# A change to a kernel

A Trainium2 kernel in raw Bass. Each change is traced through the code before it is run; then its result is given, and at the end why.

## The inputs

From the reference program:

~~~python
D_MODEL = 1024
BATCH = 1
SEQ = 256
DEPTH = 2
MEM_LEN = 256
N_EVEN = (DEPTH + 1) // 2
N_ODD = DEPTH // 2
MIX_WIDTH = D_MODEL
A_WIDTH = MIX_WIDTH // 2
A_CONV = 3
B_WIDTH = MIX_WIDTH - A_WIDTH
POOL_WINDOWS = (2, 4, 8, 16)
B_GROUP = B_WIDTH // len(POOL_WINDOWS)
IN_COLS = 3 * A_WIDTH + B_WIDTH
C_CONV = 31
XATTN_HEADS = 4
XATTN_HEAD_DIM = D_MODEL // XATTN_HEADS
D_FF = ((8 * D_MODEL // 3 + 255) // 256) * 256
N_EXPERTS = 8
TOP_K = 2
D_FF_EXPERT = 7 * D_MODEL // 2
EPS = 1e-6
DEPTH_2 = 1
CHUNK = 64
Q_BLOCK = 128
MEM_HEADS = 4
MEM_DIM = D_MODEL // MEM_HEADS
FOX_DIM = 64
FOX_W = D_MODEL // 4
FOX_HEADS = FOX_W // FOX_DIM
DIFF_QK_DIM = 32
DIFF_V_DIM = 2 * DIFF_QK_DIM
DIFF_W = D_MODEL // 4
DIFF_HEADS = DIFF_W // DIFF_V_DIM
HGRN_DIM = 128
HGRN_W = D_MODEL - FOX_W - DIFF_W
HGRN_HEADS = HGRN_W // HGRN_DIM
MIX_W = FOX_W + DIFF_W + HGRN_W
IN_SIZES = (FOX_W, FOX_W, FOX_W, FOX_HEADS, DIFF_W, DIFF_W, DIFF_W, HGRN_W, HGRN_W, HGRN_W, HGRN_W)
def setup_inputs(seed=0):
    out = dict(first_inputs(seed))
    for name, value in second_inputs(seed + 1).items():
        if name != "x":
            out[name + "_2"] = value
    return out
def setup_inputs(seed=0):
    import zlib
    import numpy as np
    out = dict(_drawn_inputs(seed))
    spreads = {}
    factors = {'xa_norm': 5.349,
     'lam_q2_2': 4.048,
     'lam_k2_2': 6.62,
     'diff_norm_g_2': 10.045,
     'hgrn_norm_g_2': 8.0,
     'fox_fb_2': 3.204,
     'lam_q1_2': 5.918,
     'lam_k1_2': 2.672}
    for name, (base, spread) in spreads.items():
        noise = np.random.default_rng([zlib.crc32(name.encode()), seed]).standard_normal(out[name].shape)
        drawn = base * np.exp(spread * noise) if base else spread * noise
        out[name] = jnp.asarray(drawn.astype(out[name].dtype))
    for name, factor in factors.items():
        out[name] = (out[name] * factor).astype(out[name].dtype)
    return out
~~~

## The kernel

This version passes the check below. Parts that the changes do not touch are left out, as marked.

~~~python
from contextlib import ExitStack
import numpy as np
import concourse.bass as bass
from concourse import mybir
F32 = mybir.dt.float32
F32R = mybir.dt.float32r
I32 = mybir.dt.int32
ALU = mybir.AluOpType
ACT = mybir.ActivationFunctionType
X = mybir.AxisListType.X
P = 128
T = 256
HALVES = T // P
D = 1024
KC = D // P
PANEL = 512
# ... lines 17 to 20 left out
EPS, LN_EPS = 1e-6, 1e-5
# ... lines 22 to 27 left out
UPTO = 99
# ... lines 29 to 66 left out
CONSTANTS, RESIDENT = constant_table()
VECTORS = [("ev_norm_mix", 8), ("ev_conv_a", 12), ("ev_pool_scale", 4), ("ev_norm_ffn", 8), ("od_norm_mix", 8),
# ... lines 69 to 73 left out
VEC_TILES = -(-sum(r for _, r in VECTORS) // P)
VEC_ROWS = sum(r for _, r in VECTORS)
VEC_LOADS = sum((VEC_AT[n] + r - 1) // P - VEC_AT[n] // P + 1 for n, r in VECTORS)
UNITS = []
UNIT = {}
# ... lines 79 to 105 stand in the diff
_unit("hq", "w_in_2", 1540, 512, True, "x")
_unit("fv", "w_in_2", 512, 260, False, "x")
_unit("dv", "w_in_2", 1284, 256, False, "x")
_unit("hf", "w_in_2", 2052, 512, False, "x")
_unit("hi", "w_in_2", 2564, 512, False, "x")
# ... lines 111 to 117 stand in the diff
    2: dict(groups=4, members=4, chunks=1, slots=6, experts=16),
}
# ... lines 120 to 128 left out
def program(nc, ins, const_in, out):
    ctx = ExitStack()
    with ctx:
        def sb(name, shape, dt=F32):
            return ctx.enter_context(nc.sbuf_tensor(name, shape, dt))
        sems = {}
        def S(name):
            if name not in sems:
                sems[name] = ctx.enter_context(nc.semaphore(name))
            return sems[name]
# ... lines 139 to 146 left out
        H = sb("H", [P, HALVES, D])
        XS = sb("XS", [P, HALVES, D])
        XT = sb("XT", [P, KC, T])
        work = sb("work", [P, 12 * 1024])
        brow = sb("brow", [P, 2, D])
# ... lines 152 to 154 left out
        ps = ctx.enter_context(nc.psum_tensor("ps", [P, 8, 512], F32))
# ... lines 156 to 160 left out
        def w_(off, *shape):
            n = int(np.prod(shape))
            v = work[:, off:off + n]
            if len(shape) == 2:
                return v.rearrange("p (a b) -> p a b", b=shape[1])
            if len(shape) == 3:
                return v.rearrange("p (a b c) -> p a b c", b=shape[1], c=shape[2])
            return v
# ... lines 169 to 177 left out
        def vec(name, r=0):
            a = VEC_AT[name] + r
            return cols[:, a:a + 1]
        IDENT, ONES = c_("ident"), c_("ones")
        prob = {n: w_(8192 if n in (3, 4) else 0, 2, 4, T) for n in range(1, 6)}
        ssq, var, std, rstd = sm(2), sm(2), sm(2), sm(2)
# ... lines 184 to 209 left out
        IOM = big_small[:, 552:568]
        PAIRW = big_small[:, 568:574].rearrange("p (k a) -> p k a", a=2)
# ... lines 212 to 220 stand in the diff
        panels = []
        unit_panel, ffn_panel = {}, {}
        for u in range(len(UNITS) + 1):
# ... lines 224 to 236 left out
            weight, layer, c0, n, columns, _ = UNITS[u]
# ... lines 238 to 254 left out
        class Steps:
            def __init__(self, eng, sem, base=0):
                self.eng, self.sem, self.base, self.n = eng, sem, base, 0
            def __call__(self, ins):
                self.n += 1
                ins.then_inc(self.sem, 1)
# ... lines 261 to 265 left out
        def _(sync):
            def load(i, wait):
                pieces, sem, value = panels[i]
# ... lines 269 to 277 left out
            def experts(k, source):
                c = MOES[k]
                slots, halves = c["slots"], stream(c)
                sync.sem_inc(moe_sem(k, "split"), slots)
                def group(g, turn):
                    for j, (kind, chunk, half) in enumerate(halves):
                        sync.wait_ge(moe_sem(k, "split"), turn * len(halves) + (j + 1))
# ... lines 285 to 290 left out
                turns = sync.value_load(count[0:1, k - 1:k], min_val=c["groups"], max_val=2 * c["groups"])
                with sync.If(turns > c["groups"]):
                    with sync.Fori(0, c["groups"]) as g:
                        group(g, g + c["groups"])
                with sync.Else():
# ... lines 296 to 302 stand in the diff
            if UPTO < 6:
                return
# ... lines 305 to 328 left out
            experts(2, second_mixture)
# ... lines 330 to 336 stand in the diff
                    v.rearrange("a k (r q) -> (a k r) q", q=P)
                at, done = VEC_AT[name], 0
                while done < rows:
                    t, r = divmod(at + done, P)
                    n = min(rows - done, P - r)
                    pool.dma_start(vrows[r:r + n, t, :], flat[done:done + n, :]).then_inc(S("vectors_loaded"), 16)
# ... lines 343 to 349 stand in the diff
            for dst, src in ((rbias, ins["router_b_2"]), (foxb, ins["fox_fb_2"][0]), (dgain, ins["diff_norm_g_2"][0]),
                             (hgain, ins["hgrn_norm_g_2"][0]), (lam4[:, 0, :], ins["lam_q1_2"][0]),
# ... lines 352 to 377 stand in the diff
            if UPTO >= 8:
                a = CONST_COLS["causal"][0]
                row(0, const_in[:, a:a + D])
                pool.wait_ge(S("fox_scored"), 1)
                pool.dma_start(XT[:, :, :].rearrange("p k t -> p (k t)")[:, 0:a - RESIDENT], const_in[:, RESIDENT:a])\
                    .then_inc(S("levels_loaded"), 16)
# ... lines 384 to 390 stand in the diff
            pool.wait_ge(S("h_final"), 1)
            pool.dma_start(out[0].rearrange("(a p) d -> p a d", p=P), H[:, :, :]).then_inc(S("out_stored"), 16)
            pool.wait_ge(S("out_stored"), 16)
        @block.tensor
        def _(pe):
            mm = nc.tensor.matmul
            seen = {"turn": 0}
            def project(name):
                u = UNIT[name]
                _, _, _, n, columns, src = UNITS[u]
# ... lines 401 to 416 left out
            def turn(src, ready, n):
                pe.wait_ge(S(ready), n)
                if seen["turn"]:
                    pe.wait_ge(S("columns_by_act"), seen["turn"])
                    pe.wait_ge(S("columns_by_vector"), seen["turn"])
                seen["turn"] += 1
                for kc in range(KC):
                    for tc in range(HALVES):
                        o = kc % 2 * T + tc * P
                        last = nc.tensor.transpose(ps[:, 4 + kc // 2, o:o + P], src[:, tc, kc * P:(kc + 1) * P], IDENT)
                last.then_inc(S("turned"), 1)
            def columns_ready():
                pe.wait_ge(S("columns_by_act"), seen["turn"])
                pe.wait_ge(S("columns_by_vector"), seen["turn"])
            def turn_probabilities(n):
                pe.wait_ge(S("probs_ready"), n)
                pr = prob[n]
                for h in range(4):
                    for mc in range(2):
                        for tc in range(2):
                            j = h * 2 + mc
                            last = nc.tensor.transpose(ps[:, 4 + j // 2, j % 2 * T + tc * P:j % 2 * T + (tc + 1) * P],
                                                       pr[:, tc, h, mc * P:(mc + 1) * P], IDENT)
# ... lines 440 to 459 stand in the diff
                    for h in range(4):
                        j = tc * 4 + h
                        for c in range(2):
# ... lines 463 to 469 stand in the diff
                                  PT[:, f // 2 * 2 + mc, :], start=(mc == 0), stop=(mc == 1))
                last.then_inc(S("attended"), 1)
                k = "ABC".index(tag) + 1
                pe.wait_ge(S("attended_by_act"), k)
                pe.wait_ge(S("attended_by_vector"), k)
                for j in range(2):
                    project(f"{tag}o{j}")
            pe.wait_ge(S("vectors_loaded"), 16 * VEC_LOADS)
# ... lines 478 to 494 stand in the diff
            pe.wait_ge(S("mixed_by_vector"), 1)
            for j in range(2):
# ... lines 497 to 503 stand in the diff
            columns_ready()
# ... lines 505 to 539 left out
            turn(XS, "xs_ready", 5)
            columns_ready()
# ... lines 542 to 548 stand in the diff
            last.then_inc(S("feature_sums"), 1)
            pe.wait_ge(S("squared"), 1)
            for kc in range(KC):
                last = mm(ps[:, 5, 0:T], ONES, SQ[:, kc, :], start=(kc == 0), stop=(kc == KC - 1))
            last.then_inc(S("feature_sums"), 1)
            pe.wait_ge(S("conformed"), 1)
            for j in range(2):
# ... lines 556 to 562 stand in the diff
                turn(src, ready, value)
                columns_ready()
# ... lines 565 to 578 left out
                mm(ps[:, 5, 16:16 + G], ONES, SEL[:, 1, 0:G], start=False, stop=True).then_inc(S("ranks_ready"), 1)
            def experts(k, x):
                c = MOES[k]
                M, NS, C, halves = c["members"], c["slots"], c["members"] * c["chunks"], stream(c)
                N = len(halves)
                PR, PT, Y, HID = w_(0, 2, P), w_(256, 2, P), w_(512, D), w_(1536, 4, P)
                def gather(turn):
                    pe.wait_ge(moe_sem(k, "picked"), turn + 1)
# ... lines 587 to 602 left out
                pe.sem_inc(moe_sem(k, "read"), SPLITS)
# ... lines 604 to 607 left out
                turns = pe.value_load(count[0:1, k - 1:k], min_val=c["groups"], max_val=2 * c["groups"])
                with pe.Fori(0, turns) as it:
                    pe.wait_ge(moe_sem(k, "gathered_split"), it + 1)
                    def turn_hidden(ch):
                        pe.wait_ge(moe_sem(k, "gated"), it * C + (ch + 2))
# ... lines 613 to 615 left out
                    for j, (kind, ch, half) in enumerate(halves):
                        pe.wait_ge(moe_sem(k, "split"), it * N + (j + 1 + NS))
                        wh, wl = w_high[:, j % SPLITS, :], w_low[:, j % SPLITS, :]
                        if kind == "down":
                            if half == 0:
                                if ch == C - 1:
                                    gather(it + 1)
                                pe.wait_ge(moe_sem(k, "hidden_split"), it * C + (ch + 1))
# ... lines 624 to 666 left out
            PT = w_(10240, KC, T)
# ... lines 668 to 758 left out
            turn(XS, "xs_ready", 9)
            columns_ready()
            for j in range(2):
# ... lines 762 to 768 stand in the diff
            experts(2, H)
        @block.scalar
        def _(act):
# ... lines 772 to 790 stand in the diff
                act.wait_ge(S("turned"), n_["turn"])
                for kc in range(4):
                    src = ps[:, 4 + kc // 2, kc % 2 * T:kc % 2 * T + T]
                    if gain is None:
                        last = A(dst[:, kc, :], src, ACT.Copy)
                    else:
                        last = A(dst[:, kc, :], src, ACT.Copy, scale=vec(gain[0], gain[1] + kc))
                last.then_inc(S("columns_by_act"), 1)
            def take(name, dst, func=ACT.Copy, **kw):
                u = UNIT[name]
                unit_ready(act, u)
                A(dst, PAIRS[u % 2], func, **kw).then_inc(S(f"unit_read{u % 2}"), 1)
            def take_columns(name, dst):
                u = UNIT[name]
                unit_ready(act, u)
                A(dst, PAIRS[u % 2].rearrange("p a (b t) -> p (a b) t", t=T), ACT.Copy).then_inc(S(f"unit_read{u % 2}"), 1)
            def softmax(n, scale, dst, src_sbuf=None):
                act.wait_ge(S("softmax_bias"), n)
                for j in range(8):
                    src = ps[:, 4 + j // 2, j % 2 * T:j % 2 * T + T] if src_sbuf is None else src_sbuf[:, j // 4, j % 4, :]
                    last = A(dst[:, j // 4, j % 4, :], src, ACT.Exp, bias=nbias[:, j:j + 1], scale=scale,
                             accum_out=den[:, j:j + 1])
                last.then_inc(S("exponentials"), 1)
# ... lines 814 to 839 stand in the diff
            rms(H, "x_loaded", 16)
# ... lines 841 to 854 stand in the diff
            columns(XT, ("ev_norm_ffn", 0))
            for f in range(FFN_TURNS):
# ... lines 857 to 859 left out
                A(w_(2048 + 512 * (f % 2), 512), PAIRS[f % 2][:, 0, :], ACT.Silu).then_inc(S("ffn_silu"), 1)
# ... lines 861 to 864 left out
            for j in range(2):
                u = UNIT[f"gate{j}"]
                unit_ready(act, u)
                if j:
# ... lines 869 to 885 stand in the diff
                c = MOES[k]
                NS, C, halves = c["slots"], c["members"] * c["chunks"], stream(c)
                N = len(halves)
                Y, SG = w_(512, D), w_(2048, PANEL)
                uses = {q: sum(1 for j in range(N) if j % NS == q) for q in range(NS)}
                def gathered_high(turn):
                    act.wait_ge(moe_sem(k, "gathered"), turn + 1)
                    if gain:
                        for kc in range(KC):
                            last = A(x_high[:, kc, :], ps[:, 5 + kc // 4, kc % 4 * P:kc % 4 * P + P], ACT.Copy,
                                     scale=vec(gain, kc))
# ... lines 897 to 902 left out
                turns = act.value_load(count[0:1, k - 1:k], min_val=c["groups"], max_val=2 * c["groups"])
                with act.Fori(0, turns) as it:
                    def silu(ch):
                        act.wait_ge(moe_sem(k, "read"), it * N + (chunk_at(ch) + 2 + SPLITS))
                        A(SG, ps[:, 0, :], ACT.Silu).then_inc(moe_sem(k, "silu"), 1)
                    def hidden_high(ch):
                        act.wait_ge(moe_sem(k, "hidden_turned"), it * C + (ch + 1))
                        A(h_high[:, :, :], ps[:, 4, :].rearrange("p (k t) -> p k t", t=P), ACT.Copy)\
                            .then_inc(moe_sem(k, "hidden_high"), 1)
                    for j in range(N):
# ... lines 913 to 919 left out
                        A(w_high[:, j % SPLITS, :], ring[:, j % NS, :], ACT.Copy).then_inc(moe_sem(k, "high"), 1)
# ... lines 921 to 923 left out
                    A(Y[:, 0:512], ps[:, 2, :], ACT.Copy).then_inc(moe_sem(k, "outputs_by_act"), 1)
# ... lines 925 to 939 left out
            A(w_(2048, 4, T), PAIRS[u % 2].rearrange("p a (b t) -> p (a b) t", t=T), ACT.Silu).then_inc(S(f"unit_read{u % 2}"), 1)
# ... lines 941 to 945 left out
            A(ffa, ffa, ACT.Ln, bias=1.0).then_inc(S("fox_log1p"), 1)
# ... lines 947 to 950 left out
            A(HFA, HFA, ACT.Ln, bias=1.0).then_inc(S("forget_log1p"), 1)
            A(KR, HFZ, ACT.Sigmoid, scale=-1.0).then_inc(S("recurrent_keys"), 1)
# ... lines 953 to 955 left out
            A(w_(6144, 2, 512), PAIRS[u % 2], ACT.Silu).then_inc(S(f"unit_read{u % 2}"), 1)
            act.wait_ge(S("keys_turned"), 1)
            A(w_(3072, 4, T), ps[:, 4:6, :].rearrange("p a (b t) -> p (a b) t", t=T), ACT.Copy).then_inc(S("keys_columns"), 1)
            PR, PT = w_(8192, 2, 4, T), w_(10240, KC, T)
# ... lines 960 to 965 left out
            for lv in range(8):
# ... lines 967 to 970 left out
                    act.wait_ge(S("diff_done"), 1)
                A(w_(8192, 4, T), ps[:, 4:6, :].rearrange("p a (b t) -> p (a b) t", t=T), ACT.Exp).then_inc(S("level_exp"), 1)
            root(src=dss, dst=dstd)
            columns(XT, None)
# ... lines 975 to 981 stand in the diff
            columns(XT, None)
            act.wait_ge(S("logits_ready"), 2)
            A(LG, ps[:, 4, 0:32].rearrange("p (a e) -> p a e", e=16), ACT.Sigmoid).then_inc(S("router_scores"), 1)
# ... lines 985 to 987 left out
        def _(dve):
            V = nc.vector
            step = Steps(dve, S("vector_step"))
            n_ = {"sq": 0, "rt": 0, "xs": 0, "turn": 0, "b0": 0, "b1": 0}
            MUL, ADD, SUB = ALU.mult, ALU.add, ALU.subtract
# ... lines 993 to 996 left out
            def rms(src, dst, eps):
                n_["sq"] += 1
                dve.wait_ge(S("squares_summed"), n_["sq"])
                V.tensor_scalar(var, ssq, 1.0 / D, eps, MUL, ADD).then_inc(S("variance_ready"), 1)
                rsqrt()
                for tc in range(2):
                    last = V.tensor_scalar(dst[:, tc, :], src[:, tc, :], rstd[:, tc:tc + 1], None, MUL)
                last.then_inc(S("xs_ready"), 1)
            def columns(dst, gain):
                n_["turn"] += 1
                dve.wait_ge(S("turned"), n_["turn"])
                for kc in range(4, 8):
                    src = ps[:, 4 + kc // 2, kc % 2 * T:kc % 2 * T + T]
                    if gain is None:
                        last = V.tensor_copy(dst[:, kc, :], src)
                    else:
                        last = V.tensor_scalar(dst[:, kc, :], src, vec(gain[0], gain[1] + kc), None, MUL)
                last.then_inc(S("columns_by_vector"), 1)
            def take(name, dst):
                u = UNIT[name]
                unit_ready(dve, u)
                V.tensor_copy(dst, PAIRS[u % 2]).then_inc(S(f"unit_read{u % 2}"), 1)
            def take_columns(name, dst):
                u = UNIT[name]
                unit_ready(dve, u)
                V.tensor_copy(dst, PAIRS[u % 2].rearrange("p a (b t) -> p (a b) t", t=T)).then_inc(S(f"unit_read{u % 2}"), 1)
            def add_unit(name, j, scale=None, signal=None):
# ... lines 1024 to 1026 left out
                if scale is None:
                    ins = V.tensor_tensor(h, h, PAIRS[u % 2], ADD)
                else:
                    ins = V.scalar_tensor_tensor(h, h, scale, PAIRS[u % 2], MUL, ADD)
                ins.then_inc(S(f"unit_read{u % 2}"), 1)
# ... lines 1032 to 1035 left out
            def use_row(b, last):
                last.then_inc(S(f"brow{b}_used"), 1)
                dve.wait_ge(S(f"brow{b}_used"), n_[f"b{b}"])
            def row(b):
                n_[f"b{b}"] += 1
                dve.wait_ge(S(f"brow{b}_loaded"), 16 * n_[f"b{b}"])
                return brow[:, b, :]
            def layer_norm(signal):
                step(V.tensor_reduce(mean, H[:, :, :], X, ADD))
                step(V.tensor_scalar(mean, mean, 1.0 / D, None, MUL))
                for tc in range(2):
                    last = V.tensor_scalar(H[:, tc, :], H[:, tc, :], mean[:, tc:tc + 1], None, SUB)
                step(last)
                for tc in range(2):
                    last = V.tensor_tensor_reduce(out=XS[:, tc, :], in0=H[:, tc, :], in1=H[:, tc, :], scale=1.0, scalar=0.0,
                                                  op0=MUL, op1=ADD, accum_out=ssq[:, tc:tc + 1])
                step(last)
                V.tensor_scalar(var, ssq, 1.0 / D, LN_EPS, MUL, ADD).then_inc(S("variance_ready"), 1)
                rsqrt()
                g = row(gain_row[0])
                for tc in range(2):
                    last = V.scalar_tensor_tensor(H[:, tc, :], H[:, tc, :], rstd[:, tc:tc + 1], g, MUL, MUL)
# ... lines 1058 to 1062 left out
                dve.sem_inc(S(signal), 1)
            gain_row = [0]
            def scores_max(n, src, scale, out_n):
                step(V.tensor_reduce(mx, src, X, ALU.max))
                V.tensor_scalar(nbias, mx, -scale, None, MUL).then_inc(S("softmax_bias"), 1)
# ... lines 1068 to 1070 left out
                flat = probs.rearrange("p a h t -> p (a h) t")
                return V.tensor_tensor(flat, flat, rden.rearrange("p (a b) -> p a b", b=1).broadcast_to([P, 8, T]), MUL)
# ... lines 1073 to 1099 stand in the diff
            dve.wait_ge(S("x_loaded"), 16)
# ... lines 1101 to 1107 stand in the diff
            unit_ready(dve, u)
            dve.wait_ge(S(f"unit_read{UNIT['in_h'] % 2}"), 1)
            V.tensor_tensor(AP_[:, :, 1:257], w_(0, 4, T), PAIRS[u % 2].rearrange("p a (b t) -> p (a b) t", t=T), MUL)\
                .then_inc(S(f"unit_read{u % 2}"), 1)
# ... lines 1112 to 1118 stand in the diff
                    wv = vec("ev_conv_a", 4 * k + b)
                    if k == 0:
                        last = V.tensor_scalar(CT[:, b, :], AP_[:, b, 0:T], wv, None, MUL)
                    else:
# ... lines 1123 to 1129 stand in the diff
                    n = 272 - 2 * size
                    step(V.tensor_tensor(nxt[:, 0:n], cur[:, 0:n], cur[:, size:size + n], ADD))
                    cur, nxt, size = nxt, (SB_ if nxt is SA else SA), size * 2
# ... lines 1133 to 1136 left out
            dve.sem_inc(S("pooled"), 1)
            dve.wait_ge(S("mixed_by_act"), 1)
            dve.wait_ge(S("mixed_by_vector"), 1)
# ... lines 1140 to 1151 stand in the diff
                return
            rms(H, XS, EPS)
            columns(XT, ("ev_norm_ffn", 0))
# ... lines 1155 to 1164 left out
            if UPTO < 4:
                dve.sem_inc(S("h_final"), 1)
# ... lines 1167 to 1174 stand in the diff
                unit_ready(dve, u)
                dve.wait_ge(S(f"unit_read{ug % 2}"), ug // 2 + 1)
# ... lines 1177 to 1186 stand in the diff
                    if k == 0:
                        last = V.tensor_scalar(CO[:, kc, :], HC[:, kc, 0:T], wv, vec("od_dw_b", kc), MUL, ADD)
# ... lines 1189 to 1191 left out
            dve.sem_inc(S("convolved"), 1)
# ... lines 1193 to 1196 left out
            V.tensor_tensor(SQ, CO, CO, MUL).then_inc(S("squared"), 1)
            dve.wait_ge(S("feature_sums"), 2)
            V.tensor_scalar(VAR, ps[:, 5, 0:T], 1.0 / D, EPS, MUL, ADD).then_inc(S("variance_ready"), 1)
            rsqrt(RST, STD)
            V.tensor_tensor(CO, CO, rep(RST), MUL).then_inc(S("standard"), 1)
            b = row(0)
            use_row(0, V.tensor_tensor(H[:, :, :], H[:, :, :], b.rearrange("p (a n) -> p a n", a=1).broadcast_to([P, 2, D]), ADD))
# ... lines 1204 to 1215 stand in the diff
                return
            def first_best(values, a, n, best, pick, tmp):
# ... lines 1218 to 1226 left out
            def ranks(k):
                c = MOES[k]
                G, M = c["groups"], c["members"]
# ... lines 1230 to 1240 left out
            def experts(k, dst, gain):
                c = MOES[k]
                M, C, halves = c["members"], c["members"] * c["chunks"], stream(c)
                N, NS = len(halves), c["slots"]
                PR, PT, Y, HID, SG = w_(0, 2, P), w_(256, 2, P), w_(512, D), w_(1536, PANEL), w_(2048, PANEL)
# ... lines 1246 to 1251 left out
                def gathered_low(turn):
                    dve.wait_ge(moe_sem(k, "gathered_high"), turn + 1)
# ... lines 1254 to 1261 left out
                def picks_ready(turn):
                    dve.wait_ge(moe_sem(k, "picks_turned"), turn + 1)
                    V.tensor_copy(PT, ps[:, 7, T:2 * T].rearrange("p (a t) -> p a t", t=P)).then_inc(moe_sem(k, "picks_ready"), 1)
                dve.sem_inc(moe_sem(k, "silu"), 1)
                dve.sem_inc(moe_sem(k, "gated"), 1)
# ... lines 1267 to 1270 left out
                turns = dve.value_load(count[0:1, k - 1:k], min_val=c["groups"], max_val=2 * c["groups"])
                with dve.Fori(0, turns) as it:
                    def hidden_rows(ch):
                        dve.wait_ge(moe_sem(k, "read"), it * N + (chunk_at(ch) + 4 + SPLITS))
                        dve.wait_ge(moe_sem(k, "silu"), it * C + (ch + 2))
# ... lines 1276 to 1385 left out
            PR, PR2, PT = w_(8192, 2, 4, T), w_(10240, 2, 4, T), w_(10240, KC, T)
# ... lines 1387 to 1399 left out
            V.tensor_copy(XS[:, :, 0:256], ps[:, 4, :].rearrange("p (a n) -> p a n", a=2)).then_inc(S("small_read"), 1)
            for which in range(2):
# ... lines 1402 to 1404 left out
                if which == 0:
                    dve.sem_inc(S("diff_map"), 1)
# ... lines 1407 to 1410 left out
            dve.sem_inc(S("probs_ready"), 1)
# ... lines 1412 to 1430 left out
            dve.sem_inc(S("diff_done"), 1)
# ... lines 1432 to 1452 left out
            OH = XS[:, :, 512:1024]
            step(V.tensor_copy(OH, ps[:, 2:4, :]))
            head_norm(h4(OH), h4(w_(9216, 2, 512)), 4, 128, hgain, 1.0)
# ... lines 1456 to 1462 stand in the diff
            layer_norm("h_ready")
# ... lines 1464 to 1470 stand in the diff
                return
            V.tensor_scalar(XS[:, :, :], H[:, :, :], ALPHA, None, MUL)
            columns(XT, None)
# ... lines 1474 to 1484 left out
            dve.sem_inc(S("chosen"), 1)
# ... lines 1486 to 1500 left out
            dve.sem_inc(S("h_final"), 1)
# ... lines 1502 to 1506 left out
def kernel(**inputs):
# ... lines 1508 to 1510 left out
    arrays, ins = {}, {}
    for name in _NAMES:
        a = np.ascontiguousarray(inputs[name])
        arrays["in_" + name] = a
        ins[name] = nc.dram_tensor("in_" + name, a.shape, F32, kind="ExternalInput").ap()
    arrays["constants"] = CONSTANTS
    const_in = nc.dram_tensor("constants", CONSTANTS.shape, F32, kind="ExternalInput").ap()
# ... lines 1518 to 1521 left out
~~~

## The check

Each version is built for the chip and then run in the instruction-level simulator with its race detector on. The run must end, and the outputs must be finite and agree with the reference within bounds. A version can fail by a data race, a semaphore race, a deadlock, NaN or inf, wrong values, a read of memory that it has not written, or a refusal by the build. The simulator fills memory that was never written with NaN and refuses most reads of bytes that still belong to an earlier tile.

## Change 1, to the kernel above

~~~diff
--- before.py
+++ after.py
@@ -79,27 +79,30 @@
 def _unit(name, weight, c0, n, columns, src, layer=0):
     UNIT[name] = len(UNITS)
     UNITS.append((weight, layer, c0, n, columns, src))
-def _attention(tag, layer, wk, wv, wq, wo, v0):
+def _memory_units(tag, layer, wk, wv, v0):
     for j in range(2):
         _unit(f"{tag}k{j}", wk, j * PANEL, PANEL, True, "memory", layer)
     for j in range(2):
         _unit(f"{tag}v{j}", wv, v0 + j * PANEL, PANEL, False, "memory", layer)
+def _query_units(tag, layer, wq, wo):
     for j in range(2):
         _unit(f"{tag}q{j}", wq, j * PANEL, PANEL, True, "x", layer)
     for j in range(2):
         _unit(f"{tag}o{j}", wo, j * PANEL, PANEL, False, "attended", layer)
 for _j, _n in enumerate(("h", "gb", "gc", "u")):
     _unit("in_" + _n, "ev_w_in", _j * PANEL, PANEL, True, "x")
+_memory_units("A", 0, "xa_wkv", "xa_wkv", D)
 for _j in range(2):
     _unit(f"mix{_j}", "ev_w_out", _j * PANEL, PANEL, False, "mixed")
-_attention("A", 0, "xa_wkv", "xa_wkv", "xa_wq", "xa_wo", D)
+_query_units("A", 0, "xa_wq", "xa_wo")
 FFN_AT = len(UNITS)
 for _j in range(2):
     _unit(f"gate{_j}", "od_pw1_w", D + _j * PANEL, PANEL, True, "x")
     _unit(f"value{_j}", "od_pw1_w", _j * PANEL, PANEL, True, "x")
+_memory_units("B", 1, "xa_wkv", "xa_wkv", D)
 for _j in range(2):
     _unit(f"pw2_{_j}", "od_pw2_w", _j * PANEL, PANEL, False, "conformed")
-_attention("B", 1, "xa_wkv", "xa_wkv", "xa_wq", "xa_wo", D)
+_query_units("B", 1, "xa_wq", "xa_wo")
 MOE1_AT = len(UNITS)
 _unit("fqk", "w_in_2", 0, 512, True, "x")
 _unit("dqk", "w_in_2", 772, 512, True, "x")
@@ -111,7 +114,8 @@
 _unit("hg", "w_in_2", 3076, 512, False, "x")
 for _j in range(2):
     _unit(f"out{_j}", "w_out_2", _j * PANEL, PANEL, False, "x")
-_attention("C", 0, "mem_wk_2", "mem_wv_2", "mem_wq_2", "mem_wo_2", 0)
+_memory_units("C", 0, "mem_wk_2", "mem_wv_2", 0)
+_query_units("C", 0, "mem_wq_2", "mem_wo_2")
 FFN_TURNS = D_FF // T
 MOES = {
     1: dict(groups=8, members=1, chunks=7, slots=7, experts=8),
@@ -212,9 +216,8 @@
         CMAX = big_small[:, 574:575]
         TOT = big_small[:, 576:584]
         router1 = sb("router1", [P, KC, 8])
-        poolw = w_(11264, 4, P)
-        sources = {"x": XT, "memory": w_(2048, KC, T), "mixed": w_(6144, KC, T), "attended": w_(10240, KC, T),
-                   "conformed": w_(10240, KC, T)}
+        poolw = brow[:, 0, 0:512].rearrange("p (g n) -> p g n", n=P)
+        sources = {"x": XT, "memory": XT, "mixed": w_(10240, KC, T), "attended": XT, "conformed": w_(2304, KC, T)}
         PAIRS = [ps[:, 0:2, :], ps[:, 2:4, :]]
         def k_major(w, layer, c0, n):
             return w[layer, :, c0:c0 + n].rearrange("(k p) n -> p k n", p=P)
@@ -296,7 +299,7 @@
                     sync.nop()
                 if k == 1:
                     sync.wait_ge(moe_sem(k, "split"), turns * len(halves) + slots)
-            last = {0: 0, 1: 6, 2: 14, 3: 14 + 22, 4: 14 + 22 + 6}
+            last = {0: 0, 1: 10, 2: 14, 3: 36, 4: 46}
             n_dense = moe1_panel if UPTO >= 5 else last[UPTO]
             for i in range(n_dense):
                 load(i, i >= SLOTS)
@@ -330,7 +333,7 @@
         @block.gpsimd
         def _(pool):
             pool.dma_start(H[:, :, :], ins["x"][0].rearrange("(a p) d -> p a d", p=P)).then_inc(S("x_loaded"), 16)
-            vrows = w_(10240, VEC_TILES, P)
+            vrows = w_(0, VEC_TILES, P)
             for name, rows in VECTORS:
                 v = ins[name]
                 flat = v.rearrange("a (r q) -> (a r) q", q=P) if len(v.shape) == 2 else \
@@ -343,7 +346,7 @@
                     done += n
             pool.dma_start(const[:, :], const_in[:, 0:RESIDENT]).then_inc(S("const_loaded"), 16)
             a, n = CONST_COLS["window"]
-            pool.dma_start(w_(8192, 4 * T), const_in[:, a:a + n]).then_inc(S("window_loaded"), 16)
+            pool.dma_start(w_(4736, 4 * T), const_in[:, a:a + n]).then_inc(S("window_loaded"), 16)
             pool.dma_start(poolw, ins["ev_pool_w"][0].rearrange("g c d -> c g d")).then_inc(S("poolw_loaded"), 16)
             pool.dma_start(router1[:, :, :], ins["od_router"][0].rearrange("(k p) e -> p k e", p=P)).then_inc(S("small_loaded"), 16)
             pool.dma_start(router, ins["router_w_2"].rearrange("(k p) e -> p k e", p=P)).then_inc(S("small_loaded"), 16)
@@ -352,26 +355,22 @@
                              (lam4[:, 1, :], ins["lam_k1_2"][0]), (lam4[:, 2, :], ins["lam_q2_2"][0]),
                              (lam4[:, 3, :], ins["lam_k2_2"][0])):
                 pool.dma_start(dst, src.partition_broadcast(P)).then_inc(S("small_loaded"), 16)
-            def memory(n, name):
-                if n == 0:
-                    pool.wait_ge(S("mixer_finished"), 1)
-                elif n == 1:
-                    pool.wait_ge(S("conv_finished"), 1)
-                else:
-                    pool.wait_ge(S("hybrid_finished"), 1)
-                pool.dma_start(w_(0, HALVES, D), ins[name][0].rearrange("(a p) d -> p a d", p=P)).then_inc(S("memory_loaded"), 16)
+            def memory(turns, name):
+                pool.wait_ge(S("turned"), turns)
+                pool.dma_start(XS[:, :, :], ins[name][0].rearrange("(a p) d -> p a d", p=P)).then_inc(S("memory_loaded"), 16)
             loads = {0: 0, 1: 0}
             def row(b, src):
                 if loads[b]:
                     pool.wait_ge(S(f"brow{b}_used"), loads[b])
                 loads[b] += 1
                 pool.dma_start(brow[:, b, :], src).then_inc(S(f"brow{b}_loaded"), 16)
+            row(1, ins["final_norm"].partition_broadcast(P))
+            if UPTO >= 1:
+                memory(1, "mem")
+            pool.wait_ge(S("pool_mixed"), 1)
             row(0, ins["od_pw2_b"][0].partition_broadcast(P))
-            row(1, ins["final_norm"].partition_broadcast(P))
-            if UPTO >= 2:
-                memory(0, "mem")
-            if UPTO >= 5:
-                memory(1, "mem")
+            if UPTO >= 4:
+                memory(5, "mem")
             if UPTO >= 7:
                 row(0, ins["ln_in_g_2"].partition_broadcast(P))
                 row(1, ins["ln_in_b_2"].partition_broadcast(P))
@@ -384,7 +383,7 @@
                 row(1, ins["ln_g_2"][0, 0].partition_broadcast(P))
                 row(0, ins["ln_b_2"][0, 0].partition_broadcast(P))
             if UPTO >= 10:
-                memory(2, "mem_2")
+                memory(10, "mem_2")
                 for j in (1, 2):
                     row(1, ins["ln_g_2"][0, j].partition_broadcast(P))
                     row(0, ins["ln_b_2"][0, j].partition_broadcast(P))
@@ -440,20 +439,20 @@
                 last.then_inc(S("probs_turned"), 1)
                 pe.wait_ge(S("probsT_by_act"), n)
                 pe.wait_ge(S("probsT_by_vector"), n)
-            def attention(tag, n, prepare):
-                prepare()
-                n_probs = n - (tag == "C")
+            def memory_projections(tag, ready, value):
+                turn(XS, ready, value)
+                columns_ready()
                 for j in range(2):
                     project(f"{tag}k{j}")
                 for j in range(2):
                     project(f"{tag}v{j}")
-                turn({"A": XS, "B": XS, "C": H}[tag], {"A": "xs_ready", "B": "xs_ready", "C": "h_ready"}[tag],
-                     {"A": 3, "B": 7, "C": 2}[tag])
+            def attention(tag, n, src, ready, value):
+                turn(src, ready, value)
                 columns_ready()
                 for j in range(2):
                     project(f"{tag}q{j}")
-                QT, KT, V, PT = w_(8192, KC, T), w_(4096, KC, T), w_(6144, HALVES, D), w_(2048, KC, T)
-                for name in (f"{tag}k1", f"{tag}v1", f"{tag}q0", f"{tag}q1"):
+                QT, KT, V, PT = w_(10240, KC, T), w_(6144, KC, T), w_(8192, HALVES, D), w_(2048, KC, T)
+                for name in (f"{tag}v0", f"{tag}v1", f"{tag}q0", f"{tag}q1"):
                     u = UNIT[name]
                     pe.wait_ge(S(f"unit_read{u % 2}"), u // 2 + 1)
                 for tc in range(2):
@@ -463,7 +462,7 @@
                             last = mm(ps[:, 4 + j // 2, j % 2 * T:j % 2 * T + T], QT[:, 2 * h + c, tc * P:(tc + 1) * P],
                                       KT[:, 2 * h + c, :], start=(c == 0), stop=(c == 1))
                 last.then_inc(S("scores_ready"), 1)
-                turn_probabilities(n_probs)
+                turn_probabilities(n - (tag == "C"))
                 for f in range(KC):
                     for mc in range(2):
                         last = mm(ps[:, 4 + f // 2, f % 2 * T:f % 2 * T + T], V[:, mc, f * P:(f + 1) * P],
@@ -478,17 +477,18 @@
             pe.wait_ge(S("const_loaded"), 16)
             for t in range(VEC_TILES):
                 n = min(P, VEC_ROWS - t * P)
-                last = nc.tensor.transpose(ps[:, 4, t * P:t * P + n], w_(10240, VEC_TILES, P)[0:n, t, :], IDENT[0:n, 0:n])
+                last = nc.tensor.transpose(ps[:, 4, t * P:t * P + n], w_(0, VEC_TILES, P)[0:n, t, :], IDENT[0:n, 0:n])
             last.then_inc(S("vectors_turned"), 1)
             pe.wait_ge(S("cols_ready"), 1)
             turn(XS, "xs_ready", 1)
             columns_ready()
             for n in ("h", "gb", "gc", "u"):
                 project("in_" + n)
+            memory_projections("A", "xs_ready", 2)
             pe.wait_ge(S("poolw_loaded"), 16)
             pe.wait_ge(S("pooled"), 1)
             for g in range(4):
-                last = mm(ps[:, 4 + g // 2, g % 2 * T:g % 2 * T + T], poolw[:, g, :], w_(5120, 4, T)[:, g, :],
+                last = mm(ps[:, 4 + g // 2, g % 2 * T:g % 2 * T + T], poolw[:, g, :], w_(0, 4, T)[:, g, :],
                           start=True, stop=True)
             last.then_inc(S("pool_mixed"), 1)
             pe.wait_ge(S("mixed_by_act"), 1)
@@ -497,7 +497,7 @@
                 project(f"mix{j}")
             if UPTO < 2:
                 return
-            attention("A", 1, lambda: (turn(w_(0, HALVES, D), "xs_ready", 2), columns_ready()))
+            attention("A", 1, XS, "xs_ready", 3)
             if UPTO < 3:
                 return
             turn(XS, "xs_ready", 4)
@@ -542,7 +542,8 @@
             for j in range(2):
                 project(f"gate{j}")
                 project(f"value{j}")
-            CO, SQ = w_(4096, KC, T), w_(6144, KC, T)
+            memory_projections("B", "xs_ready", 6)
+            CO, SQ = w_(2304, KC, T), w_(0, KC, T)
             pe.wait_ge(S("convolved"), 1)
             for kc in range(KC):
                 last = mm(ps[:, 4, 0:T], ONES, CO[:, kc, :], start=(kc == 0), stop=(kc == KC - 1))
@@ -556,7 +557,7 @@
                 project(f"pw2_{j}")
             if UPTO < 5:
                 return
-            attention("B", 2, lambda: (turn(w_(0, HALVES, D), "xs_ready", 6), columns_ready()))
+            attention("B", 2, XS, "xs_ready", 7)
             if UPTO < 6:
                 return
             def route(k, ready, value, src):
@@ -762,7 +763,8 @@
                 project(f"out{j}")
             if UPTO < 10:
                 return
-            attention("C", 6, lambda: (turn(w_(0, HALVES, D), "memory_loaded", 48), columns_ready()))
+            memory_projections("C", "memory_loaded", 48)
+            attention("C", 6, H, "h_ready", 2)
             if UPTO < 11:
                 return
             route(2, "h_ready", 3, H)
@@ -772,19 +774,19 @@
             A = nc.scalar.activation
             n_ = {"sq": 0, "sqrt": 0, "turn": 0}
             step = Steps(act, S("scalar_step"))
-            def squares(src, ready, n):
+            def squares(src, ready, n, junk=XS):
                 act.wait_ge(S(ready), n)
                 if n_["sq"]:
                     act.wait_ge(S("variance_ready"), n_["sqrt"])
                 n_["sq"] += 1
-                step(A(XS[:, 0, :], src[:, 0, :], ACT.Square, accum_out=ssq[:, 0:1]))
-                A(XS[:, 1, :], src[:, 1, :], ACT.Square, accum_out=ssq[:, 1:2]).then_inc(S("squares_summed"), 1)
+                step(A(junk[:, 0, :], src[:, 0, :], ACT.Square, accum_out=ssq[:, 0:1]))
+                A(junk[:, 1, :], src[:, 1, :], ACT.Square, accum_out=ssq[:, 1:2]).then_inc(S("squares_summed"), 1)
             def root(n=2, src=None, dst=None):
                 n_["sqrt"] += 1
                 act.wait_ge(S("variance_ready"), n_["sqrt"])
                 A(dst if dst is not None else std, src if src is not None else var, ACT.Sqrt).then_inc(S("deviation_ready"), 1)
-            def rms(src, ready, n):
-                squares(src, ready, n)
+            def rms(src, ready, n, junk=XS):
+                squares(src, ready, n, junk)
                 root()
             def columns(dst, gain, banks=(4, 5)):
                 n_["turn"] += 1
@@ -814,26 +816,24 @@
             def probs_columns(n, dst):
                 act.wait_ge(S("probs_turned"), n)
                 A(dst[:, 0:4, :], ps[:, 4:6, :].rearrange("p a (b t) -> p (a b) t", t=T), ACT.Copy).then_inc(S("probsT_by_act"), 1)
-            def attention(tag, n, gain_mem, gain_x, ready):
-                layer = gain_mem
-                MT, KT, V, QT, PT, OT = (w_(o, KC, T) for o in (2048, 4096, 6144, 8192, 2048, 10240))
-                if tag != "C":
-                    rms(w_(0, HALVES, D), "memory_loaded", 16 * ("AB".index(tag) + 1))
-                    columns(MT, ("xa_norm_mem", 8 * layer))
-                else:
-                    columns(MT, None)
-                take_columns(f"{tag}k0", KT[:, 0:4, :])
-                take(f"{tag}v0", w_(6144, HALVES, D)[:, :, 0:512])
-                if tag != "C":
+            def memory_norm(tag):
+                rms(XS, "memory_loaded", 16 * ("ABC".index(tag) + 1), junk=w_(10240, HALVES, D))
+            def memory_projections(tag, gain):
+                columns(XT, gain)
+                for j in range(2):
+                    take_columns(f"{tag}k{j}", w_(6144, KC, T)[:, 4 * j:4 * j + 4, :])
+                for j in range(2):
+                    take(f"{tag}v{j}", w_(8192, HALVES, D)[:, :, j * 512:(j + 1) * 512])
+            def attention(tag, n, gain, ready):
+                QT, PT = w_(10240, KC, T), w_(2048, KC, T)
+                if ready:
                     rms(H, *ready)
-                    columns(XT, ("xa_norm", 8 * layer))
-                else:
-                    columns(XT, None)
+                columns(XT, gain)
                 take_columns(f"{tag}q0", QT[:, 0:4, :])
                 softmax(n, 1.0 / 16, w_(0, 2, 4, T))
                 probs_columns(n - (tag == "C"), PT)
                 act.wait_ge(S("attended"), "ABC".index(tag) + 1)
-                A(OT[:, 0:4, :], ps[:, 4:6, :].rearrange("p a (b t) -> p (a b) t", t=T), ACT.Copy).then_inc(S("attended_by_act"), 1)
+                A(XT[:, 0:4, :], ps[:, 4:6, :].rearrange("p a (b t) -> p (a b) t", t=T), ACT.Copy).then_inc(S("attended_by_act"), 1)
             act.wait_ge(S("vectors_turned"), 1)
             A(cols[:, 0:VEC_ROWS], ps[:, 4, 0:VEC_ROWS], ACT.Copy).then_inc(S("cols_ready"), 1)
             act.wait_ge(S("cols_ready"), 1)
@@ -841,14 +841,16 @@
             columns(XT, ("ev_norm_mix", 0))
             take_columns("in_h", w_(0, 4, T))
             take_columns("in_gb", w_(1024, 4, T))
+            memory_norm("A")
+            memory_projections("A", ("xa_norm_mem", 0))
             act.wait_ge(S("pool_mixed"), 1)
             for g in range(4):
-                last = A(w_(6144, KC, T)[:, 4 + g, :], ps[:, 4 + g // 2, g % 2 * T:g % 2 * T + T], ACT.Copy,
+                last = A(w_(10240, KC, T)[:, 4 + g, :], ps[:, 4 + g // 2, g % 2 * T:g % 2 * T + T], ACT.Copy,
                          scale=vec("ev_pool_scale", g))
             last.then_inc(S("mixed_by_act"), 1)
             if UPTO < 2:
                 return
-            attention("A", 1, 0, 0, ("h_updated", 1))
+            attention("A", 1, ("xa_norm", 0), ("h_updated", 1))
             if UPTO < 3:
                 return
             rms(H, "h_updated", 2)
@@ -869,17 +871,20 @@
                     act.wait_ge(S("glu"), 1)
                 src = PAIRS[u % 2].rearrange("p a (b t) -> p (a b) t", t=T)
                 for b in range(4):
-                    last = A(w_(0, 4, T)[:, b, :], src[:, b, :], ACT.Sigmoid, bias=vec("od_pw1_b", 8 + 4 * j + b))
+                    last = A(w_(2304, 4, T)[:, b, :], src[:, b, :], ACT.Sigmoid, bias=vec("od_pw1_b", 8 + 4 * j + b))
                 last.then_inc(S(f"unit_read{u % 2}"), 1)
-            root(src=w_(8448, T), dst=w_(8704, T))
+                if j == 0:
+                    memory_norm("B")
+            memory_projections("B", ("xa_norm_mem", 8))
+            root(src=w_(4608, T), dst=w_(4864, T))
             act.wait_ge(S("standard"), 1)
             for kc in range(KC):
-                last = A(w_(10240, KC, T)[:, kc, :], w_(4096, KC, T)[:, kc, :], ACT.Silu, scale=vec("od_ln_g", kc),
+                last = A(w_(2304, KC, T)[:, kc, :], w_(2304, KC, T)[:, kc, :], ACT.Silu, scale=vec("od_ln_g", kc),
                          bias=vec("od_ln_b", kc))
             last.then_inc(S("conformed"), 1)
             if UPTO < 5:
                 return
-            attention("B", 2, 1, 1, ("h_updated", 3))
+            attention("B", 2, ("xa_norm", 8), ("h_updated", 3))
             if UPTO < 6:
                 return
             def experts(k, gain):
@@ -975,7 +980,8 @@
             root()
             if UPTO < 10:
                 return
-            attention("C", 6, 0, 0, None)
+            memory_projections("C", None)
+            attention("C", 6, None, None)
             root()
             if UPTO < 11:
                 return
@@ -1073,27 +1079,18 @@
             def probs_columns(n, dst):
                 dve.wait_ge(S("probs_turned"), n)
                 V.tensor_copy(dst[:, 4:8, :], ps[:, 6:8, :].rearrange("p a (b t) -> p (a b) t", t=T)).then_inc(S("probsT_by_vector"), 1)
-            def attention(tag, n, layer):
-                MT, KT, VV, QT, PT, OT = (w_(o, KC, T) for o in (2048, 4096, 6144, 8192, 2048, 10240))
-                if tag != "C":
-                    rms(w_(0, HALVES, D), w_(0, HALVES, D), EPS)
-                    columns(MT, ("xa_norm_mem", 8 * layer))
-                else:
-                    columns(MT, None)
-                take_columns(f"{tag}k1", KT[:, 4:8, :])
-                take(f"{tag}v1", w_(6144, HALVES, D)[:, :, 512:1024])
-                if tag != "C":
+            def attention(tag, n, gain):
+                QT, PT = w_(10240, KC, T), w_(2048, KC, T)
+                if gain:
                     rms(H, XS, EPS)
-                    columns(XT, ("xa_norm", 8 * layer))
-                else:
-                    columns(XT, None)
+                columns(XT, gain)
                 take_columns(f"{tag}q1", QT[:, 4:8, :])
                 dve.wait_ge(S("scores_ready"), n)
                 scores_max(n, ps[:, 4:8, :].rearrange("p a (b t) -> p (a b) t", t=T), 1.0 / 16, n)
                 normalise(n, w_(0, 2, 4, T)).then_inc(S("probs_ready"), 1)
                 probs_columns(n - (tag == "C"), PT)
                 dve.wait_ge(S("attended"), "ABC".index(tag) + 1)
-                V.tensor_copy(OT[:, 4:8, :], ps[:, 6:8, :].rearrange("p a (b t) -> p (a b) t", t=T)).then_inc(S("attended_by_vector"), 1)
+                V.tensor_copy(XT[:, 4:8, :], ps[:, 6:8, :].rearrange("p a (b t) -> p (a b) t", t=T)).then_inc(S("attended_by_vector"), 1)
                 for j in range(2):
                     add_unit(f"{tag}o{j}", j, ALPHA if tag == "C" else None)
                 update_done(f"{tag}o1")
@@ -1101,7 +1098,7 @@
             dve.wait_ge(S("cols_ready"), 1)
             rms(H, XS, EPS)
             columns(XT, ("ev_norm_mix", 0))
-            AP_, UP = w_(2048, 4, 258), w_(3200, 4, 272)
+            AP_, UP = w_(2048, 4, 258), w_(3084, 4, 272)
             V.memset(AP_, 0.0)
             step(V.memset(UP, 0.0))
             u = UNIT["in_gc"]
@@ -1112,7 +1109,10 @@
             take_columns("in_u", UP[:, :, 8:264])
             dve.wait_ge(S("unit_read0"), 2)
             dve.wait_ge(S("unit_read1"), 2)
-            CT, MIXT, INV, PO = w_(9216, 4, T), w_(6144, KC, T), w_(8192, 4, T), w_(5120, 4, T)
+            MIXT, INV, PO = w_(10240, KC, T), w_(4736, 4, T), w_(0, 4, T)
+            CT = MIXT[:, 0:4, :]
+            rms(XS, XS, EPS)
+            columns(XT, ("xa_norm_mem", 0))
             dve.wait_ge(S("window_loaded"), 16)
             for k in range(3):
                 for b in range(4):
@@ -1123,7 +1123,7 @@
                         last = V.scalar_tensor_tensor(CT[:, b, :], AP_[:, b, k:k + T], wv, CT[:, b, :], MUL, ADD)
                 step(last)
             V.tensor_tensor(MIXT[:, 0:4, :], CT, w_(1024, 4, T), MUL).then_inc(S("mixed_by_vector"), 1)
-            SA, SB_ = w_(4352, 272), w_(4640, 272)
+            SA, SB_ = w_(4172, 272), w_(4444, 272)
             for g, win in enumerate(WINDOWS):
                 cur, size, nxt = UP[:, g, :], 1, SA
                 while size < win:
@@ -1140,12 +1140,11 @@
             for j in range(2):
                 add_unit(f"mix{j}", j)
             update_done("mix1")
-            dve.sem_inc(S("mixer_finished"), 1)
             dve.sem_inc(S("h_updated"), 1)
             if UPTO < 2:
                 dve.sem_inc(S("h_final"), 1)
                 return
-            attention("A", 1, 0)
+            attention("A", 1, ("xa_norm", 0))
             dve.sem_inc(S("h_updated"), 1)
             if UPTO < 3:
                 dve.sem_inc(S("h_final"), 1)
@@ -1167,8 +1166,8 @@
                 return
             rms(H, XS, EPS)
             columns(XT, ("od_norm_mix", 0))
-            HC, CO, SQ = w_(1024, KC, 286), w_(4096, KC, T), w_(6144, KC, T)
-            MEAN, VAR, STD, RST = w_(8192, T), w_(8448, T), w_(8704, T), w_(8960, T)
+            HC, CO, SQ = w_(0, KC, 286), w_(2304, KC, T), w_(0, KC, T)
+            MEAN, VAR, STD, RST = w_(4352, T), w_(4608, T), w_(4864, T), w_(5120, T)
             step(V.memset(HC, 0.0))
             for j in range(2):
                 u, ug = UNIT[f"value{j}"], UNIT[f"gate{j}"]
@@ -1177,10 +1176,13 @@
                 src = PAIRS[u % 2].rearrange("p a (b t) -> p (a b) t", t=T)
                 for b in range(4):
                     last = V.scalar_tensor_tensor(HC[:, 4 * j + b, 15:15 + T], src[:, b, :], vec("od_pw1_b", 4 * j + b),
-                                                  w_(0, 4, T)[:, b, :], ADD, MUL)
+                                                  w_(2304, 4, T)[:, b, :], ADD, MUL)
                 last.then_inc(S(f"unit_read{u % 2}"), 1)
                 dve.wait_ge(S(f"unit_read{u % 2}"), u // 2 + 1)
                 dve.sem_inc(S("glu"), 1)
+                if j == 0:
+                    rms(XS, XS, EPS)
+            columns(XT, ("xa_norm_mem", 8))
             for k in range(CONV):
                 for kc in range(KC):
                     wv = vec("od_dw_w", KC * k + kc)
@@ -1204,12 +1206,11 @@
             for j in range(2):
                 add_unit(f"pw2_{j}", j)
             update_done("pw2_1")
-            dve.sem_inc(S("conv_finished"), 1)
             dve.sem_inc(S("h_updated"), 1)
             if UPTO < 5:
                 dve.sem_inc(S("h_final"), 1)
                 return
-            attention("B", 2, 1)
+            attention("B", 2, ("xa_norm", 8))
             dve.sem_inc(S("h_updated"), 1)
             if UPTO < 6:
                 dve.sem_inc(S("h_final"), 1)
@@ -1456,7 +1457,6 @@
             V.tensor_tensor(OH, OH, w_(6144, 2, 512), MUL).then_inc(S("xs_ready"), 1)
             dve.wait_ge(S("xs_ready"), 9)
             columns(XT, None)
-            dve.sem_inc(S("hybrid_finished"), 1)
             for j in range(2):
                 add_unit(f"out{j}", j, ALPHA)
             update_done("out1")
@@ -1464,7 +1464,8 @@
             if UPTO < 10:
                 dve.sem_inc(S("h_final"), 1)
                 return
-            attention("C", 6, 0)
+            columns(XT, None)
+            attention("C", 6, None)
             layer_norm("h_ready")
             if UPTO < 11:
                 dve.sem_inc(S("h_final"), 1)
~~~

### Trace

1. The hunks in order.
- Units: each `_attention` splits into `_memory_units` and `_query_units`. A's memory units move ahead of `mix`, B's ahead of `pw2`.
- `poolw` moves into `brow[:, 0, 0:512]`. `sources` changes: memory and attended read `XT`, mixed reads work 10240, conformed reads 2304.
- Sync: `last` becomes 0, 10, 14, 36, 46.
- Pool: `vrows` goes to 0 and the window to 4736. `memory(turns, name)` waits on `turned` and loads `XS`. The rows are reordered behind `pool_mixed`.
- PE: `memory_projections` added; QT 10240, KT 6144, V 8192, PT 2048; PO is read at 0, CO at 2304, SQ at 0.
- ACT: `junk` parameter, `memory_norm`, `memory_projections`, attended output into `XT`, conv buffers moved.
- DVE: the attention helper is cut, A/B memory norms are placed inside the mixer and conv, and offsets move. `mixer_finished`, `conv_finished` and `hybrid_finished` are removed. For C, `columns(XT, None)` comes after `layer_norm`.

2. Panel counts: 4 `in` + 4 memory + 2 `mix` = 10; +4 query/out = 14; the old table gives 22 FFN panels, so 36; +4 gate/value +4 memory +2 `pw2` = 46. These match `last`. PE order is `in`, `memory_projections("A")`, `mix`, attention, which matches the unit order; B matches likewise.

3. Mixer work space in floats: `vrows` begins at 0 and is read before `vectors_turned`, ahead of `in_h`. AP_ is 2048..3080 (4*258), UP 3084..4172 (4*272), SA 4172..4444, SB_ 4444..4716, INV 4736..5760, KT 6144..8192, V 8192..10240, MIXT 10240..12288. PO at 0..1024 replaces `in_h`, whose only printed reader is the earlier DVE multiply into AP_. No live pair overlaps.

4. Does the junk at 10240 collide with CT? ACT writes `junk` in `memory_norm("A")`. DVE runs `rms(XS, XS, EPS)`, which waits on `squares_summed`, before the first CT write. Closed by that wait.

5. `poolw` in brow 0: can `od_pw2_b` overwrite it early? `pool.wait_ge(S("pool_mixed"), 1)` stands before `row(0, ...)`, and `pool_mixed` is attached to the last pooling matmul. The Trainium skill's TensorE page says MATMULs complete in program order, so all four reads are done. No race here.

6. `turned` counts: 1 mixer, 2 memory A, 3 query A, 4 FFN, 5 conv norm, 6 memory B, 7 query B. `memory(1, "mem")` fills `XS` after turn 1 has read it. ACT then squares it after `memory_loaded` 16, DVE normalises it in place, and `xs_ready` reaches 2 for PE. `memory(5, "mem")` likewise follows turn 5, with `memory_loaded` 32 and `xs_ready` 6. The query values 3 and 7 also agree.

7. Can B deadlock? ACT reads gate0, then `memory_norm("B")`, whose `root` waits on DVE. DVE reaches its `rms` after value0, which needs PE to project gate0 and value0 only. gate1 is then released by ACT. PE's turn 6 comes after value1. No cycle in the printed lines.

8. Conv space: HC 0..2288, sigmoid 2304..3328, CO 2304..4352, MEAN 4352, VAR 4608, STD 4864, RST 5120..5376. CO is first written by DVE after its last read of the sigmoid tile. SQ 0..2048 overwrites HC after the convolution. ACT's `root(src=w_(4608, T), dst=w_(4864, T))` names VAR and STD. KT and V, from 6144 up, stay clear.

9. `XT` as memory, query and attended source: `columns` writes it after a `turned` that PE issues behind the previous projections, and the attended copies wait for `attended`, behind both query projections. PSUM banks 4 to 7: `columns_ready` in `memory_projections` holds PE until both evacuations have ended, so the pooling and mean matmuls may write there. Closed.

10. C: `memory(10, "mem_2")` waits only for `turned` >= 10 and writes all of `XS`. Turn 10 fits the route's turn as 8, a turn of the hybrid input as 9 (its line is left out), and `turn(XS, "xs_ready", 9)` as 10. What else touches `XS` after that turn? DVE order is `columns(XT, None)`, two `add_unit(f"out{j}", j, ALPHA)`, `update_done("out1")`, then `layer_norm("h_ready")`. That function runs `V.tensor_tensor_reduce(out=XS[:, tc, :], ...)` for `tc` 0 and 1, so it writes all of `XS` as scratch.

11. Is that scratch write ordered with the DMA? The DMA needs `turned` 10, which precedes the out projections. DVE waits for `turned` in `columns`, then for units and its row, and no printed wait there is on `memory_loaded` 48. The two rows loaded just before, `ln_g_2[0, 0]` and `ln_b_2[0, 0]`, wait only on earlier row uses, because `row` checks the previous `loads[b]`. They feed this layer norm, so their loading does not make the memory DMA wait for its end. Nothing orders the DMA's writes and DVE's writes to the same `XS` bytes.

12. The old code loaded mem_2 into `w_(0, HALVES, D)`, so the layer norm's scratch was harmless. Now PE also reads: `memory_projections("C", "memory_loaded", 48)` turns `XS` after the DMA and after `columns_by_vector` 10, which DVE gives before `layer_norm`. The transposes are therefore also unordered with the scratch writes. The only later wait on DVE, `h_ready` 2, sits in `attention("C", 6, H, "h_ready", 2)`, after this turn and the four projections.

13. Would a different turn number rescue it? If turn 10 were not the out turn, the threshold would be met earlier or at C's own memory turn, which itself needs the load. Neither makes `layer_norm` precede the DMA.

14. Ranking: the C-phase `XS` conflict is present on every schedule as an absence of order, DMA write against DVE write and PE read against DVE write. Squares of the centred `H` in place of mem_2 would also give wrong values, but the race detector meets the unordered access first. The mixer and conv moves hold in the printed lines. The forecast is a data race on `XS` around the layer norm ahead of the last memory attention.

Verdict before the run: it fails with a data race (chance of passing: 4 in 100).

### Result

The version failed with a data race.

~~~text
RaceCondition: Single-core race (core 0)
WRITE(XS) without proper synchronization with prior op READ(XS) which is PE instruction #6376, but this WRITE is only synchronized with PE instructions through #6375.
Prior Instruction I-4210 :  PE Matmult wait:S[columns_by_vector]>=10 out=[dt.float32@ps_set+2048:[[4096, 128], [1, 128]]] in=[dt.float32@const_set:[[640, 128], [1, 128]], dt.float32@XS_set:[[2048, 128], [1, 128]]] start_tensor_calc=True stop_tensor_calc=True is_transpose=True tile_size=(128, 128) tile_position=(0, 0) 
Current Instruction I-7103 : DVE TENSOR_TENSOR_REDUCE wait:S[vector_step]>=131 out=[dt.float32@XS_set:[[2048, 128], [1, 1024]], dt.float32@small_set:[[512, 128], [1, 1]]] in=[dt.float32@H_set:[[2048, 128], [1, 1024]], dt.float32@H_set:[[2048, 128], [1, 1024]], 0, 1] isa_opcode=174 verify=True op_name=TENSOR_TENSOR_REDUCE rd1_en=True subdim=0 shape=CustomDveShape.TTSS imm2=0.0 row=1 perf_max=0 stateful=False 
~~~

## Trying a fix

Steps 10 to 12 found it: I-7103 is the layer norm's DVE scratch write to `XS`; I-4210, PE #6376, is the transpose of mem_2 behind `columns_by_vector` 10. The load must follow that scratch; waiting on `h_ready` 2 needs no other buffer and orders the transposes too.

~~~diff
--- before.py
+++ after.py
@@ -384,4 +384,5 @@
                 row(0, ins["ln_b_2"][0, 0].partition_broadcast(P))
             if UPTO >= 10:
+                pool.wait_ge(S("h_ready"), 2)
                 memory(10, "mem_2")
                 for j in (1, 2):
~~~

The DMA now follows the layer norm, and PE's turn follows the DMA through `memory_loaded` 48, so both unordered pairs close. Both rows that the norm needs are issued before the new wait, and ACT runs its `root()` first, so no cycle shows. The count 2 matches the query turn's. `h_ready` 3 comes only after the C attention. The main risk is a fault in the unexecuted C phase or the second mixture. Chance of passing: 85 in 100.

The patched version passed the check.

The run confirms that the `h_ready` wait cures the fault; the patched version was not run on a chip. It gives up overlap of the mem_2 load with the out projections and this norm. The cause's "must follow that scratch" is too strong: DVE's scratch could instead wait for turn 11. The forecast's "unexecuted C phase" had begun: I-4210 is its transpose.

## Why change 1 failed

The message decides: a DVE write and a PE read of the same bytes must be ordered, one way or the other, and change 1 left the scratch and turn 11 unordered. In the passing kernel the last PE read of `XS` before this scratch was turn 10, and DVE's `columns(XT, None)` waits for `turned` 10. On a chip the result could be wrong: the overview page of the Trainium skill calls unsynced concurrent access to the same memory a real hazard, and PE could transpose squares.

The trace in hindsight. The forecast was right. Steps 10 to 12 decided it; step 12 names the reported pair, while step 11 put the DMA write first, a pair the message does not name. Step 12 is false in "The only later wait on DVE, `h_ready` 2": `columns_ready()` inside `memory_projections` waits for `columns_by_vector` 11, which DVE gives after `layer_norm`, before the four projections. It comes after the transposes, so the race stands. Step 1 is false in "The rows are reordered behind `pool_mixed`": the `final_norm` row is now issued before that wait, and the `od_pw2_b` row after it. Step 10 rested on a left-out hybrid turn; the message's wait confirms that C's memory turn is 11. The patched version, which keeps the mixer and conv moves of steps 3 to 9, passed in the simulator. That wrong values would follow, as step 14 says, was not run.

To carry over. When a DMA destination moves into a buffer that a helper also uses as scratch, list every write in that helper and check that each is ordered either before the load or after the reads of the loaded data.
